# A change to a kernel

A Trainium2 kernel in Tile for eight cores. Each change is traced through the code before it is run; then its result is given, and at the end why.

## The inputs

From the reference program:

~~~python
D_MODEL = 1024
BATCH = 1
SEQ = 1024
DEPTH = 1
CHUNK = 64
Q_BLOCK = 128
POOL_WIDTH = D_MODEL // 2
POOL_WINDOWS = (2, 4, 8, 16)
N_POOL_GROUPS = len(POOL_WINDOWS)
POOL_GROUP = POOL_WIDTH // N_POOL_GROUPS
SB_HEAD_DIM = 64
SB_HEADS = (D_MODEL // 2) // SB_HEAD_DIM
SB_WIDTH = SB_HEADS * SB_HEAD_DIM
IN_WIDTH = POOL_WIDTH + 3 * SB_WIDTH
N_BRANCHES = 2
D_FF = 4 * D_MODEL
RMS_EPS = 1e-6
kernel_name = "hybrid_pool_stickbreak_block"
_drawn_inputs = setup_float32
def setup_float32(seed: int = 0) -> dict:
    key = jax.random.key(0)
    ks = jax.random.split(key, 20)
    f32 = jnp.float32
    nrm = lambda k, shape, fan_in: jax.random.normal(k, shape, f32) * (fan_in ** -0.5)
    gain = lambda k, n: 1.0 + 0.02 * jax.random.normal(k, (n,), f32)
    return {
        "x": jax.random.normal(ks[0], (BATCH, SEQ, D_MODEL), f32),
        "g_pre_mix": gain(ks[1], D_MODEL),
        "w_in": nrm(ks[2], (D_MODEL, IN_WIDTH), D_MODEL),
        "w_pool_mix": nrm(ks[3], (N_POOL_GROUPS, POOL_GROUP, POOL_GROUP), POOL_GROUP),
        "pool_scale": gain(ks[4], POOL_WIDTH),
        "w_br_pool": nrm(ks[5], (POOL_WIDTH, D_MODEL), POOL_WIDTH),
        "w_br_sb": nrm(ks[6], (SB_WIDTH, D_MODEL), SB_WIDTH),
        "w_gate": nrm(ks[7], (D_MODEL, N_BRANCHES * D_MODEL), D_MODEL),
        "b_gate": 0.01 * jax.random.normal(ks[8], (N_BRANCHES * D_MODEL,), f32),
        "w_out": nrm(ks[9], (D_MODEL, D_MODEL), D_MODEL),
        "g_post_mix": gain(ks[10], D_MODEL),
        "g_pre_mlp": gain(ks[11], D_MODEL),
        "w_up": nrm(ks[12], (D_MODEL, D_FF), D_MODEL),
        "w_down": nrm(ks[13], (D_FF, D_MODEL), D_FF),
        "g_post_mlp": gain(ks[14], D_MODEL),
    }
def setup_float32(seed=0):
    import zlib
    import numpy as np
    out = dict(_drawn_inputs(seed))
    spreads = {}
    factors = {'g_pre_mix': 3.071,
     'pool_scale': 13.29,
     'b_gate': 23.428,
     'g_post_mix': 10.557,
     'g_pre_mlp': 37.414,
     'g_post_mlp': 60.537}
    for name, (base, spread) in spreads.items():
        noise = np.random.default_rng([zlib.crc32(name.encode()), seed]).standard_normal(out[name].shape)
        drawn = base * np.exp(spread * noise) if base else spread * noise
        out[name] = __import__('jax').numpy.asarray(drawn.astype(out[name].dtype))
    for name, factor in factors.items():
        out[name] = (out[name] * factor).astype(out[name].dtype)
    return out
def setup_inputs():
    return {k: jnp.asarray(v).astype(jnp.bfloat16) for k, v in setup_float32(0).items()}
~~~

## The kernel

This version passes the check below. Parts that the changes do not touch are left out, as marked.

~~~python
import functools
import ml_dtypes
import numpy as np
from concourse import bass, mybir
from concourse.libnrt import (
    TRN2_NUM_CORES_PER_NODE,
    PhysicalAddress,
    get_dma_mask_from_physical,
    logical_to_physical_core_id,
)
from concourse.kernels.custom_comms.operand import DstId, remote_transfer
BF = mybir.dt.bfloat16
FH = mybir.dt.float16
F32 = mybir.dt.float32
FR = mybir.dt.float32r
# ... lines 16 to 19 left out
EPS = 1e-6
# ... lines 21 to 30 left out
def _peers(arm):
    lg = arm.logical
    base = lg - lg % 8
    return _phys(arm.node_id_4)[base:base + 8], lg % 8
# ... lines 35 to 39 left out
def _spread(me, peers):
# ... lines 41 to 44 left out
    out, taken = {}, 0
    for p in sorted(peers, key=lambda p: bin(masks[p]).count("1")):
        m = masks[p]
        if bin(m).count("1") == 16:
            m = m & ~cross
        out[p] = _pick(m, 2, taken)
        taken |= out[p]
    return out
@functools.cache
def _pair_plan(node_id_4):
    phys_of = [logical_to_physical_core_id(lg, node_id_4, trn_type="TRN2") for lg in range(NODE)]
    out = {}
    for lg, ps in enumerate(phys_of):
        pd = phys_of[lg ^ 1]
        out[ps] = (pd, get_dma_mask_from_physical(ps, pd))
    return out
def _block(rank):
    return 4 * (rank % 2) + rank // 2
def _bands():
    t = np.arange(128)
    d = t[None, :] - t[:, None]
    tab = np.zeros((8, 128, 3, 128), np.float32)
    for c in range(8):
        w = WINDOWS[c // 2]
        eye = (d == 0).astype(np.float32)
        near = ((d >= 0) & (d < w)).astype(np.float32)
        tab[c, :, 0] = near / w - eye
        tab[c, :, 1] = ((d + 128 < w) & (d + 128 >= 0)) / w
        tab[c, :, 2] = near / np.minimum(t + 1, w)[None, :] - eye
    return tab.astype(np.float16)
def kernel(tc, ins, outs):
    nc = tc.nc
    x2 = ins["x"][0]
    out = outs[0][0]
    eye = np.eye(128)
    ki, qi = np.arange(128)[:, None], np.arange(128)[None, :]
    c_id16 = nc.inline_tensor(eye.astype(np.float16), name="c_id16")
    cb = np.stack([eye, np.where(ki < qi, 3e38, 0.0), np.where(ki < qi, 3e38, -1e30)], 1).astype(ml_dtypes.bfloat16)
    c_b = nc.inline_tensor(np.ascontiguousarray(cb), name="c_b")
    tri = np.stack([-(ki >= qi).astype(np.float32), -np.ones((128, 128), np.float32), eye.astype(np.float32)], 1)
    c_tri = nc.inline_tensor(np.ascontiguousarray(tri), name="c_tri")
    c_band = nc.inline_tensor(_bands(), name="c_band")
    POOL = [mybir.EngineType.Pool]
    with (
        tc.sbuf_pool(name="const", bufs=1) as cp,
        tc.sbuf_pool(name="wts", bufs=1) as wp,
        tc.sbuf_pool(name="work", bufs=1) as wk,
        tc.sbuf_pool(name="rg", bufs=1) as rg,
        tc.tile_pool(name="psA", bufs=4, space=bass.MemoryType.PSUM) as psA,
        tc.tile_pool(name="psG", bufs=2, space=bass.MemoryType.PSUM) as psG,
        tc.tile_pool(name="psT", bufs=2, space=bass.MemoryType.PSUM) as psT,
    ):
        class Region:
            def __init__(self, base, size):
                self.base, self.size, self.at, self.tags = base, size, base, {}
            def tile(self, shape, dt, name, tag=None, bufs=1):
                n = int(np.prod(shape[1:])) * (2 if dt in (BF, FH) else 4)
                n = (n + 31) // 32 * 32
                if tag in self.tags:
                    off = self.tags[tag]
                else:
                    off = self.at
                    self.at += n * bufs
                    assert self.at <= self.base + self.size, (name, self.at - self.base, self.size)
                    if tag:
                        self.tags[tag] = off
                kw = dict(tag=tag) if tag else {}
                return rg.tile(list(shape), dt, name=name, offset=off, bufs=bufs, **kw)
            def again(self):
                return Region(self.base, self.size)
        KB = 1024
        early = Region(0, 45 * KB)
        attn = Region(45 * KB, 40 * KB - 256)
        gate = Region(85 * KB - 256, 32 * KB)
        def ps(dt=F32, shape=(128, 512)):
            return psA.tile(list(shape), dt, name="ps", tag="ps")
        def pg_(dt=F32, shape=(128, 512)):
            return psG.tile(list(shape), dt, name="pg", tag="pg")
        def psacc(dt=F32, shape=(128, 512)):
            return psT.tile(list(shape), dt, name="acc", tag="acc")
# ... lines 125 to 134 stand in the diff
            nc.sync.dma_start(out=xb[j][:], in_=x2[128 * j:128 * (j + 1), :])
        def load_w(i):
            off = sp * 64 + (0 if i == 3 else 512 * (i + 1))
            nc.sync.dma_start(
                out=wraw[:, :, i * 64:(i + 1) * 64],
                in_=ins["w_in"][:, bass.ds(off, 64)].rearrange("(k p) c -> p k c", p=128),
            )
# ... lines 142 to 148 stand in the diff
        load_x(2)
        load_x(3)
        load_w(2)
        load_w(3)
# ... lines 153 to 161 stand in the diff
        idle = cp.tile([128, 128], FH, name="idle")
        nc.gpsimd.memset(idle[:], 0.0)
        warm = psacc()
        def keep_warm(n, after=None):
            for _ in range(n):
                w_ = nc.tensor.matmul(warm[:, 0:128], lhsT=idle[:], rhs=idle[:], start=True, stop=True)
                if after is not None:
                    tc.add_manual_dep(w_.ins, after.ins.name, order, reason="between transposes")
# ... lines 170 to 176 stand in the diff
                for arm in tc.SwitchCoreId(POOL, n=2 * NODE):
                    body(cc, arm)
                if total is not None:
                    cc.wait_inc(cc.sems[0], total, acquire=[dst])
                return cc.wait_inc(cc.sems[1], passed.remote_sem_inc(), acquire=[dst])
        def all_to_all(dst, src):
            def body(cc, arm):
                peers, me = _peers(arm)
                eng = _spread(int(arm) % NODE, tuple(peers))
                lo = 64 * (me % 2)
                cc.remote_dma_fused([
                    remote_transfer(dst_ids=[DstId(rid=arm.pa.rid, pnc=PhysicalAddress.from_phys(p).pnc)],
                                    dma_engine_mask=eng[p], remote_sem=cc.sems[0].sem,
                                    src=src[:, _block(r), :], dst=dst[lo:lo + 64, me // 2, :])
                    for r, p in enumerate(peers)
                ])
            return exchange(dst[:], body, 16)
        def pair_send(dst, src):
            def body(cc, arm):
                pd, msk = _pair_plan(arm.node_id_4)[int(arm) % NODE]
                assert msk == 0xFFFF
                cc.remote_dma_fused([
                    remote_transfer(dst_ids=[DstId(rid=arm.pa.rid, pnc=PhysicalAddress.from_phys(pd).pnc)],
# ... lines 200 to 210 stand in the diff
        oth = [early.tile([128, 2, 8, 128], FH, name=f"oth{g}") for g in range(2)]
        ssx = cp.tile([128, 5], F32, name="ssx")
        lnx = cp.tile([128, 5], F32, name="lnx")
        rsx = cp.tile([128, 5], F32, name="rsx")
        vu = wk.tile([128, 8, 128], FH, name="vu")
        op = wk.tile([128, 8, 128], FH, name="op")
        last = {}
        def chain(inst, eng):
            if eng in last:
                tc.add_manual_dep(inst.ins, last[eng].ins.name, order, reason="issue order")
            last[eng] = inst
            return inst
        def rstd(j, src):
            junk = early.tile([128, 1024], BF, name="junk", tag="junk", bufs=2)
            c = slice(j, j + 1)
            chain(nc.scalar.activation(out=junk[:], in_=src[:], func=ACT.Square, accum_out=ssx[:, c]), "a")
            chain(nc.scalar.activation(out=lnx[:, c], in_=ssx[:, c], func=ACT.Ln, scale=1.0 / 1024, bias=epsc[:, 0:1]), "a")
            return chain(nc.scalar.activation(out=rsx[:, c], in_=lnx[:, c], func=ACT.Exp, scale=-0.5), "a")
        def diag(j):
            dg = early.tile([128, 128], FH, name=f"dg{j}")
            chain(nc.vector.tensor_scalar(out=dg[:], in0=id16[:], scalar1=rsx[:, j:j + 1], scalar2=None, op0=ALU.mult), "v")
            return dg
        def turn(j, dg):
            out_ = []
            for half in range(2):
                pt = ps(F32, (128, 4, 128))
                for k in range(4):
                    kk = 4 * half + k
                    chain(nc.tensor.matmul(pt[:, k, :], lhsT=xb[j][:, kk * 128:(kk + 1) * 128], rhs=dg[:], start=True, stop=True), "p")
                out_.append(pt)
            return out_
        def evac(j, pts, half):
            sl = slice(4 * half, 4 * half + 4)
            chain(nc.vector.tensor_tensor(out=own[:, j, sl, :], in0=pts[half][:], in1=gpre32[:, sl].unsqueeze(2).to_broadcast([128, 4, 128]), op=ALU.mult), "v")
        wait_for = mybir.DependencyInfo(mybir.DependencyClass.Sync, mybir.DependencyReason.DATA)
        def pace(dmas, i):
# ... lines 247 to 255 stand in the diff
        arrived = cp.tile([1, 4], FH, name="arrived")
        q2, k2 = qT[:].rearrange("p (a c) -> p a c", a=2), kT[:].rearrange("p (a c) -> p a c", a=2)
# ... lines 258 to 264 stand in the diff
                side = bass.ds((ap_ + (0 if mine else 1)) % 2, 1)
                for dst, h, scale in ((q2, 0, 0.125), (k2, 64, 1.0)):
                    chain(nc.scalar.activation(out=dst[0:64, side, cs].rearrange("p a c -> p (a c)"), in_=pq[h:h + 64].rearrange("p a b -> p (a b)"), func=ACT.Copy, scale=scale), "a")
            return leave
        def project_vu(src, lo, nb, mine):
            bs = slice(lo, lo + nb)
            pv = psacc(F32, (128, nb, 128))
            for r in range(nb):
                for k in range(8):
                    chain(nc.tensor.matmul(pv[:, r, :], lhsT=src[:, r, k, :], rhs=wraw[:, k, 128:256], start=(k == 0), stop=(k == 7)), "p")
            def leave():
                side = bass.ds((vp + (0 if mine else 1)) % 2, 1)
                chain(nc.vector.tensor_copy(out=v2[:, side, bs, :].rearrange("p a b c -> p (a b) c"), in_=pv[:]), "v")
            return leave
        with tc.collective(replica_groups=GROUPS, shared_outs=[t[:] for t in oth], sems=3) as cc:
            passed = cc.remote_sem_update_broadcast(cc.sems[2]).ins
            def swap(g):
                for arm in tc.SwitchCoreId(POOL, n=2 * NODE):
                    pd, msk = _pair_plan(arm.node_id_4)[int(arm) % NODE]
                    for j in range(2):
                        cc.remote_dma_fused([
                            remote_transfer(dst_ids=[DstId(rid=arm.pa.rid, pnc=PhysicalAddress.from_phys(pd).pnc)],
                                            dma_engine_mask=msk, remote_sem=cc.sems[g].sem,
                                            src=own[:, 2 * g + j, :, :], dst=oth[g][:, j, :, :])
                        ])
# ... lines 290 to 295 stand in the diff
            pt1 = turn(1, diag(1))
            evac(0, pt0, 1)
            qk0 = project_qk(own[:, 0:1], 0, 1, True)
            evac(1, pt1, 0)
            evac(1, pt1, 1)
            mark = swap(0)
            gatekeeper0 = nc.gpsimd.memset(arrived[:, 2:3], 0.0)
            tc.add_manual_dep(gatekeeper0.ins, mark.ins.name, order, reason="behind the sends")
            qk1 = project_qk(own[:, 1:2], 1, 1, True)
            pt2 = turn(2, diag(2))
            vu0 = project_vu(own[:, 0:1], 0, 1, True)
            vu1 = project_vu(own[:, 1:2], 1, 1, True)
            evac(2, pt2, 0)
            evac(2, pt2, 1)
            pt3 = turn(3, diag(3))
            qk0()
            qk1()
            soft = nc.scalar.preload_act_table_set("softplus")
            tc.add_manual_dep(soft.ins, last["a"].ins.name, order, reason="after the norms")
            last["a"] = soft
            vu0()
            qk2 = project_qk(own[:, 2:3], 2, 1, True)
            vu2 = project_vu(own[:, 2:3], 2, 1, True)
            evac(3, pt3, 0)
            evac(3, pt3, 1)
            vu1()
            vu2()
            qk2()
            qk3 = project_qk(own[:, 3:4], 3, 1, True)
            vu3 = project_vu(own[:, 3:4], 3, 1, True)
            qk3()
            vu3()
            mark = swap(1)
            cc.wait_inc(cc.sems[2], passed.remote_sem_inc(), acquire=[t[:] for t in oth])
        gatekeeper = nc.gpsimd.memset(arrived[:, 3:4], 0.0)
        tc.add_manual_dep(gatekeeper.ins, mark.ins.name, order, reason="behind the sends")
        for g in range(2):
            project_qk(oth[g][:], 2 * g, 2, False)()
            project_vu(oth[g][:], 2 * g, 2, False)()
        hTo = wk.tile([128, 8, 128], FH, name="hTo")
        chain(nc.vector.tensor_copy(out=hTo[:], in_=own[:, bass.ds(vp // 2, 1), :, :].rearrange("p a k c -> p (a k) c")), "v")
        def rows(tile, src, lo, hi, per):
            out_ = []
            for i in range(lo, hi, per):
                d = nc.sync.dma_start(
                    out=tile[:, i:i + per, :], in_=src[i * 128:(i + per) * 128, :].rearrange("(k p) c -> p k c", p=128)
                )
                out_.append(d)
            return out_
        stream = [
            nc.sync.dma_start(out=band[:], in_=c_band[bass.ds(sp, 1)].rearrange("o p a b -> p (o a) b")),
            nc.sync.dma_start(out=trit[:].bitcast(F32), in_=c_tri[:, :, :]),
            nc.sync.dma_start(out=cbt[:], in_=c_b[:, :, :]),
        ]
        wg = gate.tile([128, 8, 2048], BF, name="wg")
        for i in range(8):
            for h in range(2):
                d = nc.sync.dma_start(
                    out=wg[:, 4 * h:4 * h + 4, i * 256:(i + 1) * 256],
# ... lines 355 to 366 stand in the diff
        stream += rows(wbp, ins["w_br_pool"], 0, 4, 1)
        wbs = wp.tile([128, 4, 1024], BF, name="wbs")
        stream += rows(wbs, ins["w_br_sb"], 0, 4, 1)
        wo = wp.tile([128, 8, 1024], BF, name="wo")
        stream += rows(wo, ins["w_out"], 0, 8, 1)
        stream.append(nc.sync.dma_start(out=xo[:], in_=x2[bass.ds((sp // 2) * 128, 128), :]))
        gpm = cp.tile([128, 1024], BF, name="gpm")
        stream.append(nc.sync.dma_start(out=gpm[:], in_=ins["g_post_mix"][:].partition_broadcast(128)))
        gpo = cp.tile([128, 1024], BF, name="gpo")
        early2 = early.again()
        gate2 = gate.again()
        attn2 = attn.again()
        wu = early2.tile([128, 8, 2048], BF, name="wu")
        for i in range(8):
            for h in range(2):
                stream.append(nc.sync.dma_start(
                    out=wu[:, 4 * h:4 * h + 4, i * 256:(i + 1) * 256],
# ... lines 384 to 392 stand in the diff
                b = 4 * h + r
                nc.tensor.matmul(pp[:, r, :], lhsT=vu[:, b, :], rhs=band[:, 2 if b == 0 else 0, :], start=True, stop=(b == 0))
                if b:
                    nc.tensor.matmul(pp[:, r, :], lhsT=vu[:, b - 1, :], rhs=band[:, 1, :], start=False, stop=True)
            if h:
                nc.vector.tensor_copy(out=op[64:128, 4:8, :], in_=pp[64:128])
            else:
                nc.scalar.activation(out=op[64:128, 0:4, :], in_=pp[64:128], func=ACT.Copy)
        poR = wk.tile([128, 4, 128], FH, name="poR")
        all_to_all(poR, op[64:128])
        def zmat(pz, j, q0, n, first):
            nc.tensor.matmul(pz, lhsT=kT[:, j * 128:(j + 1) * 128], rhs=qT[:, q0:q0 + n], start=first, stop=True, skip_group_check=True)
        def span(h, j):
            q0 = max(128 * j, 512 * h)
            return q0, 512 * (h + 1) - q0, j >= 4 * h
        L, S, Z = {}, {}, {}
        pair = psacc()
        for h in range(2):
            for j in range(4 * h + 3, -1, -1):
                q0, n, diag = span(h, j)
                if h == 0 and j % 2:
                    pz, first = pair[:, (0 if j == 3 else 128):][:, 0:n], j == 3
                else:
                    pz, first = ps()[:, 0:n], True
                zmat(pz, j, q0, n, first)
                if (h == 0 and j % 2) or (h == 1 and j < 4):
                    Z[h, j] = pz
                lp = attn.tile([128, n], FR, name=f"L{h}_{j}")
                a = nc.scalar.activation(out=lp[:], in_=pz, func=ACT.Softplus)
                tc.add_manual_dep(a.ins, soft.ins.name, order, reason="table first")
                if diag:
                    nc.vector.tensor_tensor(out=lp[:, 0:128], in0=lp[:, 0:128].bitcast(F32), in1=keep, op=ALU.min)
                L[h, j] = lp
                if j > 0:
                    fresh = 128 if diag else 0
                    if n == fresh:
                        S[h, j] = lp
                        continue
                    s = attn.tile([128, n], FR, name=f"S{h}_{j}")
                    if fresh:
                        nc.vector.tensor_copy(out=s[:, 0:128], in_=lp[:, 0:128].bitcast(F32))
                    prev = S[h, j + 1]
                    nc.vector.tensor_tensor(out=s[:, fresh:n], in0=lp[:, fresh:n].bitcast(F32), in1=prev[:, :].bitcast(F32), op=ALU.add)
                    S[h, j] = s
        def weights(h, j):
            q0, n, diag = span(h, j)
            pz = Z.get((h, j))
            if pz is None:
                pz = ps()[:, 0:n]
                zmat(pz, j, q0, n, True)
            nc.tensor.matmul(pz, lhsT=trit[:, 0, :], rhs=L[h, j][:], start=False, stop=True, skip_group_check=True)
            if j < 4 * h + 3:
                fresh = 128 if diag else 0
                nc.tensor.matmul(pz[:, fresh:n], lhsT=trit[:, 1, :], rhs=S[h, j + 1][:], start=False, stop=True, skip_group_check=True)
            if diag:
                nc.vector.tensor_tensor(out=pz[:, 0:128], in0=pz[:, 0:128], in1=mask, op=ALU.min)
            at = attn.tile([128, 512], FH, name="at", tag="at", bufs=5)
            nc.scalar.activation(out=at[:, 0:n], in_=pz, func=ACT.Exp)
            return at
        def values(h, j, at, po):
            q0, n, diag = span(h, j)
            return nc.tensor.matmul(po[:, q0 - 512 * h:512], lhsT=vu[:, j, :], rhs=at[:, 0:n], start=(j == (0, 3)[h]), stop=(j == 4 * h + 3), skip_group_check=True)
        po = psacc()
        for h, js in ((1, (3, 2, 1, 0, 4, 5, 6, 7)), (0, (3, 1, 0, 2))):
            ats = {}
            for j in js:
                ats[j] = weights(h, j)
                if h == 1:
                    values(h, j, ats[j], po)
            if h == 0:
                po = psacc()
                for j in range(4):
                    av = values(h, j, ats[j], po)
            nc.vector.tensor_copy(out=op[0:64, 4 * h:4 * h + 4, :], in_=po[0:64, :].rearrange("p (a b) -> p a b", a=4))
# ... lines 467 to 474 stand in the diff
                mm = c * 4 + m
                for k in range(8):
                    last_gate = nc.tensor.matmul(pg[:, m, :], lhsT=wg[:, k, mm * 128:(mm + 1) * 128], rhs=hTo[:, k, :], start=(k == 0), stop=(k == 7))
            for m in range(4):
                mm = c * 4 + m
                t = nc.scalar.activation(out=tg[:, mm, :], in_=pg[:, m, :], func=ACT.Tanh, scale=0.5, bias=bgh[:, mm:mm + 1])
            return t, last_gate
        mp = wk.tile([128, 8, 128], F32, name="mp")
        gates(0)
        pm = psacc(F32, (128, 4, 128))
        for g in range(4):
# ... lines 486 to 492 stand in the diff
            for m in range(4):
                mm = c * 4 + m
                for g in range(4):
                    nc.tensor.matmul(py[:, m, :], lhsT=wbp[:, g, mm * 128:(mm + 1) * 128], rhs=ym[:, g, :], start=(g == 0), stop=(g == 3))
            sl = slice(c * 4, (c + 1) * 4)
# ... lines 498 to 505 stand in the diff
        stream += tail
        for i in range(len(stream) - len(tail), len(stream)):
            pace(stream, i)
        mT = wk.tile([128, 8, 128], FH, name="mT")
        ms = early2.tile([128, 8, 128], F32, name="ms")
        for c in range(2):
            py = ps(F32, (128, 4, 128))
            for m in range(4):
                mm = c * 4 + m
                for g in range(4):
                    mm_ = nc.tensor.matmul(py[:, m, :], lhsT=wbs[:, g, mm * 128:(mm + 1) * 128], rhs=oR[:, g, :], start=(g == 0), stop=(g == 3))
                    tc.add_manual_dep(mm_.ins, last_gate.ins.name, order, reason="after the gates")
# ... lines 518 to 554 stand in the diff
            sl = slice(n * 512, (n + 1) * 512)
# ... lines 556 to 566 stand in the diff
                pa_ = ps(F32, (128, 4, 128))
                for m in range(4):
                    mm = c * 4 + m
                    for k in range(8):
                        nc.tensor.matmul(pa_[:, m, :], lhsT=wu[:, k, mm * 128:(mm + 1) * 128], rhs=src[:, k, :], start=(k == 0), stop=(k == 7))
                ar = early2.tile([128, 4, 128], F32, name="ar", tag="ar", bufs=2)
                nc.scalar.activation(out=ar[:], in_=pa_[:], func=ACT.Relu)
                nc.vector.tensor_tensor(out=aT[:, w, c * 4:(c + 1) * 4, :], in0=ar[:], in1=ar[:], op=ALU.mult)
        snd = early2.tile([128, 1024], FR, name="snd")
# ... lines 576 to 603 stand in the diff
            for arm in tc.SwitchCoreId(POOL + [mybir.EngineType.SP], n=2 * NODE):
                peers, me = _peers(arm)
                if me:
                    for n in range(4):
                        cc.remote_dma_fused([
                            remote_transfer(dst_ids=[DstId(rid=arm.pa.rid, pnc=PhysicalAddress.from_phys(peers[0]).pnc)],
                                            dma_engine_mask=get_dma_mask_from_physical(peers[me], peers[0]), remote_sem=cc.sems[n].sem,
                                            src=res[:, n * 256:(n + 1) * 256], dst=halves[n][:, _block(me), :])
                        ])
                else:
                    nc.sync.dma_start(out=out[0:128, :], in_=res[:])
                    got = sum(bin(get_dma_mask_from_physical(p, peers[0])).count("1") for p in peers[1:])
                    for n in range(4):
                        cc.wait_inc(cc.sems[n], got, acquire=[halves[n][:]])
                        nc.sync.dma_start(out=view[:, 1:8, n * 256:(n + 1) * 256], in_=halves[n][:, 1:8, :])
            cc.wait_inc(cc.sems[4], passed.remote_sem_inc(), acquire=[h[:] for h in halves])
~~~

## The check

Each version is built for the chip and then run in the instruction-level simulator with its race detector on. The run must end, and the outputs must be finite and agree with the reference within bounds. A version can fail by a data race, a semaphore race, a deadlock, NaN or inf, wrong values, a read of memory that it has not written, or a refusal by the build. The simulator fills memory that was never written with NaN and refuses most reads of bytes that still belong to an earlier tile. Tile gives a tile its slot at its first write; tiles of one tag take their slots in the order in which the code first writes them, while other ready work may be reordered; a deadlock over slots is found when the kernel is built.

## Change 1, to the kernel above

~~~diff
--- before.py
+++ after.py
@@ -125,10 +125,12 @@
         cbt = cp.tile([128, 3, 128], BF, name="cbt")
         idb, keep, mask = cbt[:, 0, :], cbt[:, 1, :], cbt[:, 2, :]
         nc.scalar.preload_act_table_set("natural_log_exp_and_others")
-        gpre = cp.tile([128, 8], BF, name="gpre")
-        nc.scalar.dma_start(out=gpre[:], in_=ins["g_pre_mix"][:].rearrange("(k p) -> p k", p=128))
+        rowv = cp.tile([36, 128], BF, name="rowv")
+        nc.scalar.dma_start(out=rowv[0:8, :], in_=ins["g_pre_mix"][:].rearrange("(k p) -> k p", p=128))
         id16 = cp.tile([128, 128], FH, name="id16")
         nc.scalar.dma_start(out=id16[:], in_=c_id16[:, :])
+        for at, n, key in ((8, 16, "b_gate"), (24, 4, "pool_scale"), (28, 8, "g_pre_mlp")):
+            nc.scalar.dma_start(out=rowv[at:at + n, :], in_=ins[key][:].rearrange("(k p) -> k p", p=128))
         xb = [early.tile([128, 1024], BF, name=f"xb{j}") for j in range(4)]
         wraw = early.tile([128, 8, 256], BF, name="wraw")
         def load_x(j):
@@ -142,7 +144,6 @@
         load_x(0)
         sp = nc.sync.partition_id()
         vp = nc.vector.partition_id()
-        ap_ = nc.scalar.partition_id()
         load_x(1)
         load_w(0)
         load_w(1)
@@ -153,9 +154,6 @@
         xo = wk.tile([128, 1024], BF, name="xo")
         trit = cp.tile([128, 3, 128], FR, name="trit")
         band = cp.tile([128, 3, 128], FH, name="band")
-        bg = cp.tile([128, 16], BF, name="bg")
-        psc = cp.tile([128, 4], BF, name="psc")
-        gpl = cp.tile([128, 8], BF, name="gpl")
         qT = wk.tile([128, 1024], FH, name="qT")
         kT = wk.tile([128, 1024], FH, name="kT")
         order = mybir.DependencyInfo(mybir.DependencyClass.NoSync, mybir.DependencyReason.DATA)
@@ -170,7 +168,7 @@
         keep_warm(30)
         epsc = cp.tile([128, 2], F32, name="epsc")
         nc.gpsimd.memset(epsc[:, 0:1], EPS)
-        nc.gpsimd.memset(epsc[:, 1:2], float(np.log(0.5)))
+        nc.gpsimd.memset(epsc[:, 1:2], -0.5)
         def exchange(dst, body, total, sem=0):
             with tc.collective(replica_groups=GROUPS, shared_outs=[dst], sems=2) as cc:
                 passed = cc.remote_sem_update_broadcast(cc.sems[1]).ins
@@ -200,11 +198,9 @@
                                     dma_engine_mask=msk, remote_sem=cc.sems[0].sem, src=src, dst=dst)
                 ])
             return exchange(dst, body, 16)
-        gpre32 = cp.tile([128, 8], F32, name="gpre32")
-        nc.gpsimd.tensor_copy(out=gpre32[:], in_=gpre[:])
-        bg32 = cp.tile([128, 16], F32, name="bg32")
-        psc32 = cp.tile([128, 4], F32, name="psc32")
-        gpl32 = cp.tile([128, 8], F32, name="gpl32")
+        cols = cp.tile([128, 36], F32, name="cols")
+        gpre32, bg32, psc32, gpl32 = cols[:, 0:8], cols[:, 8:24], cols[:, 24:28], cols[:, 28:36]
+        bgh = cp.tile([128, 16], F32, name="bgh")
         nc.gpsimd.memset(qT[64:128, :], 0.0)
         nc.gpsimd.memset(kT[64:128, :], 0.0)
         own = early.tile([128, 4, 8, 128], FH, name="own")
@@ -247,9 +243,9 @@
             tc.add_manual_dep(dmas[i].ins, dmas[i - 4].ins.name, wait_for, reason="four in flight")
         def hold(dmas, gate0, gate_):
             for i, d in enumerate(dmas):
-                if i < 4:
+                if i < 5:
                     tc.add_manual_dep(d.ins, gate0.ins.name, wait_for, reason="after the exchange")
-                elif i < 8:
+                elif i < 9:
                     tc.add_manual_dep(d.ins, gate_.ins.name, wait_for, reason="after the exchange")
                 else:
                     pace(dmas, i)
@@ -258,7 +254,7 @@
         v2 = vu[:].rearrange("p (a b) c -> p a b c", a=2)
         def project_qk(src, lo, nb, mine):
             cs = slice(lo * 128, (lo + nb) * 128)
-            pq = pg_(F32, (128, nb, 128))
+            pq = (pg_ if mine else ps)(F32, (128, nb, 128))
             for k in range(8):
                 chain(nc.tensor.matmul(pq[:], lhsT=wraw[:, k, 0:128], rhs=src[:, :, k, :], start=(k == 0), stop=(k == 7)), "p")
             def leave():
@@ -290,6 +286,11 @@
                 return cc.wait_inc(cc.sems[g], 32, acquire=[oth[g][:]])
             for j in range(4):
                 e = rstd(j, xb[j])
+            ap_ = nc.scalar.partition_id()
+            tp = pg_(F32, (128, 36))
+            chain(nc.tensor.matmul(tp[:], lhsT=rowv[:], rhs=id16[0:36, 0:36], start=True, stop=True), "p")
+            chain(nc.vector.tensor_copy(out=cols[:], in_=tp[:]), "v")
+            nc.gpsimd.tensor_scalar(out=bgh[:], in0=bg32, scalar1=0.5, scalar2=None, op0=ALU.mult)
             pt0 = turn(0, diag(0))
             keep_warm(14, last["p"])
             evac(0, pt0, 0)
@@ -355,12 +356,6 @@
                     in_=ins["w_gate"][512 * h:512 * (h + 1), i * 256:(i + 1) * 256].rearrange("(k p) c -> p k c", p=128),
                 )
                 stream.append(d)
-            if i == 1:
-                stream += [
-                    nc.sync.dma_start(out=bg[:], in_=ins["b_gate"][:].rearrange("(m p) -> p m", p=128)),
-                    nc.sync.dma_start(out=psc[:], in_=ins["pool_scale"][:].rearrange("(g p) -> p g", p=128)),
-                    nc.sync.dma_start(out=gpl[:], in_=ins["g_pre_mlp"][:].rearrange("(k p) -> p k", p=128)),
-                ]
         wmix = wp.tile([128, 4, 128], BF, name="wmix")
         stream.append(nc.sync.dma_start(out=wmix[:], in_=ins["w_pool_mix"][:, :, :].rearrange("g p d -> p g d")))
         wbp = wp.tile([128, 4, 1024], BF, name="wbp")
@@ -384,9 +379,6 @@
                     in_=ins["w_up"][512 * h:512 * (h + 1), i * 256:(i + 1) * 256].rearrange("(k p) c -> p k c", p=128),
                 ))
         hold(stream, gatekeeper0, gatekeeper)
-        nc.gpsimd.tensor_copy(out=bg32[:], in_=bg[:])
-        nc.gpsimd.tensor_copy(out=psc32[:], in_=psc[:])
-        nc.gpsimd.tensor_copy(out=gpl32[:], in_=gpl[:])
         for h in range(2):
             pp = ps(F32, (128, 4, 128))
             for r in range(4):
@@ -467,8 +459,6 @@
         oR = wk.tile([128, 4, 128], FH, name="oR")
         mark = all_to_all(oR, op[0:64])
         tg = wk.tile([128, 16, 128], F32, name="tg")
-        bgh = cp.tile([128, 16], F32, name="bgh")
-        nc.vector.tensor_scalar(out=bgh[:], in0=bg32[:], scalar1=0.5, scalar2=None, op0=ALU.mult)
         def gates(c):
             pg = (ps if c == 1 else pg_)(F32, (128, 4, 128))
             for m in range(4):
@@ -486,7 +476,7 @@
             mm_ = nc.tensor.matmul(pm[:, g, :], lhsT=wmix[:, g, :], rhs=poR[:, g, :], start=True, stop=True)
             tc.add_manual_dep(mm_.ins, av.ins.name, order, reason="after attention")
         ym = wk.tile([128, 4, 128], FH, name="ym")
-        nc.vector.tensor_tensor(out=ym[:], in0=pm[:], in1=psc32[:].unsqueeze(2).to_broadcast([128, 4, 128]), op=ALU.mult)
+        nc.vector.tensor_tensor(out=ym[:], in0=pm[:], in1=psc32.unsqueeze(2).to_broadcast([128, 4, 128]), op=ALU.mult)
         gates(1)
         for c in range(2):
             py = ps(F32, (128, 4, 128))
@@ -498,8 +488,6 @@
             nc.vector.scalar_tensor_tensor(out=mp[:, sl, :], in0=tg[:, sl, :], scalar=1.0, in1=py[:], op0=ALU.add, op1=ALU.mult)
         for c in range(2, 4):
             tanh, last_gate = gates(c)
-        table = nc.scalar.preload_act_table_set("natural_log_exp_and_others")
-        tc.add_manual_dep(table.ins, tanh.ins.name, order, reason="after the last tanh")
         wd = attn2.tile([128, 16, 1024], BF, name="wd")
         tail = rows(wd, ins["w_down"], 0, 16, 1)
         tail.append(nc.sync.dma_start(out=gpo[:], in_=ins["g_post_mlp"][:].partition_broadcast(128)))
@@ -518,37 +506,42 @@
             sl = slice(c * 4, (c + 1) * 4)
             nc.vector.scalar_tensor_tensor(out=ms[:, sl, :], in0=tg[:, 8 + c * 4:8 + (c + 1) * 4, :], scalar=1.0, in1=py[:], op0=ALU.add, op1=ALU.mult)
             nc.vector.tensor_tensor(out=mT[:, sl, :], in0=ms[:, sl, :], in1=mp[:, sl, :], op=ALU.add)
-        pmx = [psacc(), psacc()]
-        for half in range(2):
-          for n in range(2):
-            for m in range(4 * half, 4 * half + 4):
-                nc.tensor.matmul(pmx[n][:], lhsT=mT[:, m, :], rhs=wo[:, m, n * 512:(n + 1) * 512], start=(m == 0), stop=(m == 7))
+        PARTS = ((0, 512), (512, 896), (896, 1024))
+        pmx = [psacc(), psacc(), ps()]
+        for part, ms_ in ((0, range(4)), (1, range(4)), (0, range(4, 8)), (1, range(4, 8)), (2, range(8))):
+            lo, hi = PARTS[part]
+            for m in ms_:
+                nc.tensor.matmul(pmx[part][:, 0:hi - lo], lhsT=mT[:, m, :], rhs=wo[:, m, lo:hi], start=(m == 0), stop=(m == 7))
         stat = cp.tile([128, 16], F32, name="stat")
         def sq(i, p):
             jk = gate2.tile([128, 512], F32, name="jk", tag="jk", bufs=2)
-            a = nc.scalar.activation(out=jk[:], in_=p, func=ACT.Square, accum_out=stat[:, i:i + 1])
-            tc.add_manual_dep(a.ins, table.ins.name, order, reason="table first")
+            return nc.scalar.activation(out=jk[:, 0:p.shape[-1]], in_=p, func=ACT.Square, scale=1.0 / 32, accum_out=stat[:, i:i + 1])
+        def rms(i, base, dst):
+            nc.gpsimd.tensor_tensor(out=dst, in0=stat[:, i:i + 1], in1=base, op=ALU.add)
+            nc.gpsimd.tensor_tensor(out=dst, in0=dst, in1=epsc[:, 1:2], op=ALU.pow)
         tm = gate2.tile([128, 1024], FH, name="tm")
         x1 = gate2.tile([128, 1024], F32, name="x1")
         h2T = gate2.tile([128, 8, 128], BF, name="h2T")
         dgs = gate2.tile([128, 128], FH, name="dgs")
-        for n in range(2):
-            sl = slice(n * 512, (n + 1) * 512)
-            sq(n, pmx[n][:])
-            nc.vector.tensor_tensor(out=tm[:, sl], in0=pmx[n][:], in1=gpm[:, sl], op=ALU.mult)
-            if n == 0:
-                nc.vector.tensor_scalar(out=stat[:, 2:3], in0=stat[:, 0:1], scalar1=0.25 / 1024, scalar2=EPS, op0=ALU.mult, op1=ALU.add)
+        def scaled(part):
+            lo, hi = PARTS[part]
+            chain(nc.vector.tensor_tensor(out=tm[:, lo:hi], in0=pmx[part][:, 0:hi - lo], in1=gpm[:, lo:hi], op=ALU.mult), "v")
+        for part in range(3):
+            sq(part, pmx[part][:, 0:PARTS[part][1] - PARTS[part][0]])
+        scaled(0)
+        scaled(1)
+        chain(nc.vector.scalar_tensor_tensor(out=stat[:, 3:4], in0=stat[:, 0:1], scalar=4 * EPS, in1=stat[:, 1:2], op0=ALU.add, op1=ALU.add), "v")
+        rms(2, stat[:, 3:4], stat[:, 4:5])
         hps = [pg_(F32, (128, 4, 128)) for n in range(2)]
         for k in range(8):
             nc.tensor.matmul(hps[k // 4][:, k % 4, :], lhsT=xo[:, k * 128:(k + 1) * 128], rhs=idb, start=(k % 4 == 0), stop=False, skip_group_check=True)
-        nc.scalar.activation(out=stat[:, 3:4], in_=stat[:, 1:2], func=ACT.Ln, scale=0.25 / 1024, bias=stat[:, 2:3])
-        nc.scalar.activation(out=stat[:, 4:5], in_=stat[:, 3:4], func=ACT.Exp, scale=-0.5, bias=epsc[:, 1:2])
-        nc.vector.tensor_scalar(out=dgs[:], in0=id16[:], scalar1=stat[:, 4:5], scalar2=None, op0=ALU.mult)
+        chain(nc.vector.tensor_scalar(out=dgs[:], in0=id16[:], scalar1=stat[:, 4:5], scalar2=None, op0=ALU.mult), "v")
+        scaled(2)
         for k in range(8):
             nc.tensor.matmul(hps[k // 4][:, k % 4, :], lhsT=tm[:, k * 128:(k + 1) * 128], rhs=dgs[:], start=False, stop=(k % 4 == 3), skip_group_check=True)
         for k in range(4):
             nc.scalar.activation(out=h2T[:, k, :], in_=hps[0][:, k, :], func=ACT.Copy, scale=gpl32[:, k:k + 1])
-        turned = nc.vector.tensor_tensor(out=h2T[:, 4:8, :], in0=hps[1][:], in1=gpl32[:, 4:8].unsqueeze(2).to_broadcast([128, 4, 128]), op=ALU.mult)
+        turned = chain(nc.vector.tensor_tensor(out=h2T[:, 4:8, :], in0=hps[1][:], in1=gpl32[:, 4:8].unsqueeze(2).to_broadcast([128, 4, 128]), op=ALU.mult), "v")
         h2P = gate2.tile([128, 8, 128], BF, name="h2P")
         mark = pair_send(h2P[:], h2T[:])
         for n in range(2):
@@ -556,11 +549,8 @@
             xs = nc.vector.scalar_tensor_tensor(out=x1[:, sl], in0=tm[:, sl], scalar=stat[:, 4:5], in1=xo[:, sl], op0=ALU.mult, op1=ALU.add)
             tc.add_manual_dep(xs.ins, turned.ins.name, order, reason="later")
             sq(5 + n, x1[:, sl])
-        nc.vector.tensor_tensor(out=stat[:, 7:8], in0=stat[:, 5:6], in1=stat[:, 6:7], op=ALU.add)
-        nc.scalar.activation(out=stat[:, 8:9], in_=stat[:, 7:8], func=ACT.Ln, scale=1.0 / 1024, bias=epsc[:, 0:1])
-        nc.scalar.activation(out=stat[:, 9:10], in_=stat[:, 8:9], func=ACT.Exp, scale=-2.0)
-        nc.vector.tensor_scalar(out=stat[:, 9:10], in0=stat[:, 9:10], scalar1=1.0 / 1024, scalar2=None, op0=ALU.mult)
-        nc.vector.tensor_scalar(out=stat[:, 10:11], in0=stat[:, 8:9], scalar1=-1.0, scalar2=None, op0=ALU.mult)
+        nc.vector.scalar_tensor_tensor(out=stat[:, 7:8], in0=stat[:, 5:6], scalar=EPS, in1=stat[:, 6:7], op0=ALU.add, op1=ALU.add)
+        nc.vector.tensor_scalar(out=stat[:, 8:9], in0=stat[:, 7:8], scalar1=stat[:, 7:8], scalar2=EPS, op0=ALU.mult, op1=ALU.mult)
         aT = gate2.tile([128, 2, 16, 128], BF, name="aT")
         for w, src in ((0, h2T), (1, h2P)):
             for c in range(4):
@@ -576,28 +566,30 @@
         rcv = attn2.tile([128, 1024], FR, name="rcv")
         halves = [wk.tile([128, 8, 256], BF, name=f"part{n}") for n in range(4)]
         t2 = gate2.tile([128, 1024], F32, name="t2")
-        for w in (1, 0):
-            for n in range(2):
-                sl = slice(n * 512, (n + 1) * 512)
-                p = psacc()
-                for m in range(16):
-                    nc.tensor.matmul(p[:], lhsT=aT[:, w, m, :], rhs=wd[:, m, sl], start=(m == 0), stop=(m == 15 and w == 1))
-                if w == 1:
-                    nc.vector.tensor_copy(out=snd[:, sl], in_=p[:])
-                else:
-                    nc.tensor.matmul(p[:], lhsT=trit[:, 2, :], rhs=rcv[:, sl], start=False, stop=True)
-                    sq(11 + n, p[:])
-                    nc.vector.tensor_tensor(out=t2[:, sl], in0=p[:], in1=gpo[:, sl], op=ALU.mult)
-                    if n == 0:
-                        nc.vector.tensor_scalar(out=stat[:, 13:14], in0=stat[:, 11:12], scalar1=stat[:, 9:10], scalar2=EPS, op0=ALU.mult, op1=ALU.add)
-            if w == 1:
-                pair_send(rcv[:], snd[:])
-        nc.scalar.activation(out=stat[:, 14:15], in_=stat[:, 12:13], func=ACT.Ln, scale=stat[:, 9:10], bias=stat[:, 13:14])
-        nc.scalar.activation(out=stat[:, 15:16], in_=stat[:, 14:15], func=ACT.Exp, scale=-0.5, bias=stat[:, 10:11])
+        for n in range(2):
+            sl = slice(n * 512, (n + 1) * 512)
+            p = psacc()
+            for m in range(16):
+                nc.tensor.matmul(p[:], lhsT=aT[:, 1, m, :], rhs=wd[:, m, sl], start=(m == 0), stop=(m == 15))
+            nc.vector.tensor_copy(out=snd[:, sl], in_=p[:])
+        pair_send(rcv[:], snd[:])
+        pdn = [psacc(), psacc(), pg_()]
+        for n, (lo, hi) in enumerate(PARTS):
+            p = pdn[n][:, 0:hi - lo]
+            for m in range(16):
+                nc.tensor.matmul(p, lhsT=aT[:, 0, m, :], rhs=wd[:, m, lo:hi], start=(m == 0), stop=False)
+            nc.tensor.matmul(p, lhsT=trit[:, 2, :], rhs=rcv[:, lo:hi], start=False, stop=True)
+            sq(11 + n, p)
+            if n < 2:
+                chain(nc.vector.tensor_tensor(out=t2[:, lo:hi], in0=p, in1=gpo[:, lo:hi], op=ALU.mult), "v")
+                chain(nc.vector.tensor_tensor(out=stat[:, 8:9], in0=stat[:, 11 + n:12 + n], in1=stat[:, 8:9], op=ALU.add), "v")
+        rms(13, stat[:, 8:9], stat[:, 15:16])
         res = wk.tile([128, 1024], BF, name="res")
         for n in range(4):
             sl = slice(n * 256, (n + 1) * 256)
-            nc.vector.scalar_tensor_tensor(out=res[:, sl], in0=t2[:, sl], scalar=stat[:, 15:16], in1=x1[:, sl], op0=ALU.mult, op1=ALU.add)
+            if n == 3:
+                chain(nc.vector.tensor_tensor(out=t2[:, 896:1024], in0=pdn[2][:, 0:128], in1=gpo[:, 896:1024], op=ALU.mult), "v")
+            chain(nc.vector.scalar_tensor_tensor(out=res[:, sl], in0=t2[:, sl], scalar=stat[:, 15:16], in1=x1[:, sl], op0=ALU.mult, op1=ALU.add), "v")
         view = out.rearrange("(r p) f -> p r f", p=128)
         with tc.collective(replica_groups=GROUPS, shared_outs=[h[:] for h in halves], sems=5) as cc:
             passed = cc.remote_sem_update_broadcast(cc.sems[4]).ins
~~~

### Trace

1. The diff in order.
 - `rowv` [36,128] replaces `gpre` and takes four row-wise loads on the ACT queue. `ap_` leaves the top, and `bg`, `psc` and `gpl` go.
 - `epsc[:, 1:2]` becomes -0.5. `cols` [128,36] F32 now backs `gpre32`, `bg32`, `psc32` and `gpl32`, and `bgh` is allocated early.
 - `hold` uses bounds 5 and 9. `project_qk` of the received halves uses tag `ps`.
 - A PE transpose into `tp` (tag `pg`), a DVE copy and a Pool `bgh` are added. Three stream DMAs, three Pool copies and the DVE `bgh` are removed.
 - The table preload after tanh is removed. `pmx` has three parts, `sq` scales by 1/32, and `rms` on Pool uses add and pow.
 - The MLP norm is rewritten in `stat`, the down projection is split into two loops with `pdn`, and the `t2` tail moves into the `res` loop.

2. Are all rows of `rowv` written before the matmul reads them? Row 0:8 comes from `g_pre_mix` (1024 = 8×128). The loop gives 8:24 (2048 = 16×128), 24:28 (512 = 4×128) and 28:36 (1024). The total is 36 with no hole. `lhsT=rowv[:]` has K=36, M=128, and `rhs=id16[0:36, 0:36]` has N=36, so `tp` is [128,36] with `tp[p,r] = rowv[r,p]`. Column 8+m holds b_gate[m*128+p], which matches the old `(m p) -> p m`. The slices 0:8, 8:24, 24:28 and 28:36 agree with the rows. The bf16 by fp16 product with an identity accumulates in fp32 and is exact.

3. Who writes `cols` before each reader? The DVE copy covers [128,36] and is chained ahead of `diag(0)` and the first `evac`. `bgh` is written by Pool from SBUF `bg32`; no PSUM operand is involved. `psc32.unsqueeze(2)` is taken on a slice, and `gpl32[:, k:k+1]` and `gpre32[:, sl]` slice a slice, giving the same shapes as before. The removed DMAs had no other printed reader.

4. Does tag `pg` (2 slots) stall? First writes run `tp`, qk0, qk1, qk2, qk3. `tp` frees after its copy, which precedes `diag(0)` on "v". qk1 takes that slot. qk2 needs qk0's slot, and `qk0()` is written before qk2's matmuls; qk3 needs qk1's, and `qk1()` is also earlier. The received halves take one `ps` slot each and leave immediately, when all eight `turn` tiles have been evacuated. No cycle appears.

5. Is `ap_` bound before use? It is read only inside `leave()`, first called at `qk0()`, after the assignment. The assignment is in the same function, so the closure finds it. It sits on ACT after `rstd`, still before the copies that index with it.

6. `hold`: stream entries 0 to 4 (band, trit, cbt, two `wg` pieces) wait on `gatekeeper0`, 5 to 8 on `gatekeeper`, and 9 waits on 5 through `pace`. Every edge points to an earlier instruction. The new Pool `bgh` stands before `swap(0)` and waits only on local loads, PE and DVE, so no peer is needed to release it.

7. First norm. `pmx` is twice the mixture, since the gate is (1+tanh)/2. The needed factor is 0.5/sqrt(mean(p²)/4+eps) = 1/sqrt(mean(p²)+4eps). Square with scale 1/32 sums to mean(p²) contributions. `stat[3] = stat0 + 4*EPS + stat1`; `rms(2, ...)` adds stat2 and raises to `epsc[:, 1:2]` = -0.5. The values agree, and the base is positive. The old `epsc[:, 1:2]` reader, the Exp bias, is removed. Pool add and pow read and write SBUF only, per partition; the Trainium skill does not list which ALU ops Pool takes, so a refusal of pow cannot be excluded by it.

8. `pmx` parts: widths 512, 384 and 128, each starting at m=0 and stopping at m=7, in three separate banks. Interleaving parts 0 and 1 therefore lets no start clear another group's bits. Are the `tm` columns complete? `scaled(0)`, `scaled(1)` and `scaled(2)` cover 0:512, 512:896 and 896:1024; the k=7 matmul uses 896:1024 and waits for `scaled(2)`. On chain "v", `scaled(2)` follows `dgs`, which follows `rms(2)`, which needs `sq(2)`, an ACT read of `pmx[2]`. Nothing there needs `scaled(2)`. ACT and DVE reads of one bank raise a collision unless ordered, as the Trainium skill's PSUM page states; the tile tracker orders same-bank pairs within a tensor.

9. Second norm. v = stat5 + EPS + stat6 = mean(x1²)+eps. `stat[8] = v*v*EPS`. The un-normalised MLP yields y' with y = y'/v, so the final factor is 1/sqrt(mean(y'²)+eps·v²). The loop adds stat11 at n=0 and stat12 at n=1 to stat8, and `rms(13, ...)` adds stat13. That matches. `stat[:, 8:9]` is written before the loop in program order.

10. Tag `acc` in the tail: `pmx[0]`, `pmx[1]`, two `p` of w=1, then `pdn[0]` and `pdn[1]`. `p` frees after the copy to `snd`, ahead of `pair_send`; the PE then fills `pdn` and waits for `rcv`. `pdn[2]` takes a `pg` slot long freed by the `h2T` reads. Could Pool block? `rms(13)` follows the rcv wait and the final sends need `res`, which needs `rms(13)`: one direction only.

11. `t2`: 0:512 and 512:896 are written in the loop, 896:1024 at n=3 before that `res` piece. Pieces n=0 to 2 read up to 768. Nothing is read unwritten.

12. The removed table preload: after tanh only Square, Copy and Relu remain. The Trainium skill's ScalarE page says cheap functions appear in every set, naming relu, copy and identity, and gives a back-end pass that places needed loads. Square is not left to a missing table.

13. Space in bytes per partition. Regions end at 117·1024−256 = 119552. `wp`: 1024+8192+8192+16384 = 33792. `wk`: 48128 with `tg`, `mp`, `mT`, `halves` and `res`. `cp`: about 8384. The sum is 209856 against about 208 KiB. The change itself replaces 288 bytes by 416, a growth of 128, which fits. `gate2` reaches 26880 of 32768.

14. The forecast is a pass. The riskiest new access is the Pool pow through `rms`, where legality rests on an unseen rule; its data is closed by `nc.gpsimd.memset(epsc[:, 1:2], -0.5)` and by the SBUF-only operands. Next is the late `tm` column block, closed by `scaled(2)` standing before the second hps loop.

Verdict before the run: it passes the check (chance of passing: 77 in 100).

### Result

The version passed the check.

## Why change 1 passed

A near version was refused by the build:

~~~text
AssertionError: tensor_scalar on nc.gpsimd: op0=add and op1=pow must each be one of bypass, add, subtract, mult, max, min, is_equal, is_gt, is_ge, is_le, is_lt, the Pool engine's TENSOR_SCALAR op set (neuron-cc: NCC_IXCG966 "Instruction engine check failed (Pool)"; a bit-vector op pair is a Vector-engine-only form there, NCC_IBIR766). not_equal and the bit-vector ops run on nc.vector.tensor_scalar; divide, pow, mod and abs_max on neither engine's tensor_scalar
~~~

From that version to this one:

~~~diff
--- before.py
+++ after.py
@@ -169,5 +169,5 @@
         epsc = cp.tile([128, 2], F32, name="epsc")
         nc.gpsimd.memset(epsc[:, 0:1], EPS)
-        nc.gpsimd.memset(epsc[:, 1:2], float(np.log(0.5)))
+        nc.gpsimd.memset(epsc[:, 1:2], -0.5)
         def exchange(dst, body, total, sem=0):
             with tc.collective(replica_groups=GROUPS, shared_outs=[dst], sems=2) as cc:
@@ -518,5 +518,6 @@
             return nc.scalar.activation(out=jk[:, 0:p.shape[-1]], in_=p, func=ACT.Square, scale=1.0 / 32, accum_out=stat[:, i:i + 1])
         def rms(i, base, dst):
-            return nc.gpsimd.tensor_scalar(out=dst, in0=stat[:, i:i + 1], scalar1=base, scalar2=-0.5, op0=ALU.add, op1=ALU.pow)
+            nc.gpsimd.tensor_tensor(out=dst, in0=stat[:, i:i + 1], in1=base, op=ALU.add)
+            nc.gpsimd.tensor_tensor(out=dst, in0=dst, in1=epsc[:, 1:2], op=ALU.pow)
         tm = gate2.tile([128, 1024], FH, name="tm")
         x1 = gate2.tile([128, 1024], F32, name="x1")
~~~

The easiest place to break was the inverse square root moved to Pool. `rms` writes it as two instructions, `tensor_tensor` with `op=ALU.add` and then `tensor_tensor` with `op=ALU.pow`, the exponent read from `epsc[:, 1:2]`. The near version had one `nc.gpsimd.tensor_scalar` with `op0=ALU.add, op1=ALU.pow`, and the build stopped it: the message lists Pool's TENSOR_SCALAR ops, pow is absent, and pow is said to run on neither engine's `tensor_scalar`. That rule comes from the message. The two-input form is outside the quoted set, and this version was built and passed.

The exponent is the other half: `nc.gpsimd.memset(epsc[:, 1:2], -0.5)` replaces log(0.5), which would have been the exponent otherwise; the old Exp bias that read that column is gone. The build error names only the op pair, so a wrong exponent was not run.

All operands are [128,1] in SBUF and start at the same partition. The second Pool instruction therefore reads on each core what the same core wrote, and the skill page's stale read between different Q7 cores does not arise. The simulator's pass says nothing about pow on a chip.

The trace in hindsight. The forecast was right. One count in step 1 is false: the diff removes four Pool copies, not three, since `nc.gpsimd.tensor_copy(out=gpre32[:], in_=gpre[:])` goes as well as those into `bg32`, `psc32` and `gpl32`; nothing in the forecast rests on it. Step 7 decided it: it derived 1/sqrt(mean(p²)+4eps), tied the exponent to -0.5 and placed both `rms` operands in SBUF. It left "a refusal of pow cannot be excluded", a guess on the builder; the pass settles that the `tensor_tensor` form is accepted, while the near message shows the doubt was real for `tensor_scalar`. The recounted space sum, 119552 + 33792 + 48128 + 8384 = 209856 bytes, stands, as does the growth of 128. Step 9's eps·v² algebra holds too. Step 6's `hold` bounds and step 10's slot order gave no deadlock. The trace named no second fault.

To carry over. When arithmetic moves to Pool, check each op against the set allowed for that instruction form, since pow was refused in `tensor_scalar` and accepted in `tensor_tensor`. When a constant column is reused as an exponent, check its new value and that its old readers are gone.
